# Attention probabilities times values: masked split shared between VectorE and ScalarE, with value differences from GpSimd

A Trainium2 kernel in raw Bass, reviewed for correctness before it was run.

## The reference

~~~python
import jax, jax.numpy as jnp
from jax import lax
import numpy as np
D_MODEL = 1024
BATCH = 1
SEQ = 2048
DEPTH = 1
ATTN_HEADS = 8
ATTN_KV_HEADS = 2
ATTN_HEAD_DIM = 64
ATTN_GROUP = ATTN_HEADS // ATTN_KV_HEADS
WINDOW = 128
ATTN_BLOCK = 128
ROT_DIM = ATTN_HEAD_DIM // 4
ROPE_THETA = 500000.0
ATTN_Q_WIDTH = ATTN_HEADS * ATTN_HEAD_DIM
ATTN_KV_WIDTH = ATTN_KV_HEADS * ATTN_HEAD_DIM
DN_HEADS = 4
DN_KEY_DIM = 128
DN_VAL_DIM = 128
DN_CONV = 4
DN_CHUNK = 64
DN_K_WIDTH = DN_HEADS * DN_KEY_DIM
DN_V_WIDTH = DN_HEADS * DN_VAL_DIM
DN_CONV_DIM = 2 * DN_K_WIDTH + DN_V_WIDTH
MIX_WIDTH = ATTN_Q_WIDTH + DN_V_WIDTH
FFN_HIDDEN = ((-(-8 * D_MODEL // 3) + 255) // 256) * 256
NORM_EPS = 1e-6
IN_SPLIT_SIZES = (ATTN_Q_WIDTH, ATTN_KV_WIDTH, ATTN_KV_WIDTH, DN_CONV_DIM,
                  DN_HEADS, DN_HEADS, DN_V_WIDTH, D_MODEL, D_MODEL)
IN_WIDTH = sum(IN_SPLIT_SIZES)
kernel_name = "hybrid_swa_sink_gdn_swiglu_adaln"
F32 = jnp.float32
def rms_norm(x, gain):
    xf = x.astype(F32)
    y = xf * lax.rsqrt(jnp.mean(xf * xf, axis=-1, keepdims=True) + NORM_EPS)
    return (y * gain.astype(F32)).astype(x.dtype)
def l2_norm(x):
    return x * lax.rsqrt(jnp.sum(x * x, axis=-1, keepdims=True) + NORM_EPS)
def modulate(h, shift, scale):
    return h * (1 + scale[:, None, :]) + shift[:, None, :]
def partial_rope(x, cos, sin):
    half = ROT_DIM // 2
    x1 = x[..., :half].astype(F32)
    x2 = x[..., half:ROT_DIM].astype(F32)
    rot = jnp.concatenate([x1 * cos - x2 * sin, x2 * cos + x1 * sin], axis=-1)
    return jnp.concatenate([rot.astype(x.dtype), x[..., ROT_DIM:]], axis=-1)
def sliding_window_attention(q, k, v, sinks):
    B, S = q.shape[0], q.shape[1]
    nb = S // ATTN_BLOCK
    qb = q.astype(F32).reshape(B, nb, ATTN_BLOCK, ATTN_KV_HEADS, ATTN_GROUP, ATTN_HEAD_DIM)
    def with_prev(t):
        tb = t.astype(F32).reshape(B, nb, ATTN_BLOCK, ATTN_KV_HEADS, ATTN_HEAD_DIM)
        prev = jnp.pad(tb, ((0, 0), (1, 0), (0, 0), (0, 0), (0, 0)))[:, :-1]
        return jnp.concatenate([prev, tb], axis=2)
    kb = with_prev(k)
    vb = with_prev(v)
    s = jnp.einsum('bnqhgd,bnkhd->bnhgqk', qb, kb) * (ATTN_HEAD_DIM ** -0.5)
    qi = jnp.arange(ATTN_BLOCK)[:, None] + ATTN_BLOCK
    kj = jnp.arange(2 * ATTN_BLOCK)[None, :]
    dist = qi - kj
    band = (dist >= 0) & (dist < WINDOW)
    key_pos = jnp.arange(nb)[:, None] * ATTN_BLOCK + kj - ATTN_BLOCK
    valid = band[None] & (key_pos >= 0)[:, None, :]
    s = jnp.where(valid[None, :, None, None], s, -jnp.inf)
    sink = sinks.astype(F32).reshape(ATTN_KV_HEADS, ATTN_GROUP)[None, None, :, :, None, None]
    m = jnp.maximum(jnp.max(s, axis=-1, keepdims=True), sink)
    p = jnp.exp(s - m)
    probs = p / (jnp.sum(p, axis=-1, keepdims=True) + jnp.exp(sink - m))
    o = jnp.einsum('bnhgqk,bnkhd->bnqhgd', probs, vb)
    return o.reshape(B, S, ATTN_Q_WIDTH)
def causal_short_conv(x, w):
    y = lax.conv_general_dilated(x, w, window_strides=(1,), padding=[(DN_CONV - 1, 0)],
                                 dimension_numbers=('NWC', 'WIO', 'NWC'),
                                 feature_group_count=x.shape[-1])
    return jax.nn.silu(y)
def gated_delta_rule(q, k, v, g, beta):
    B, S, H, dk = q.shape
    dv = v.shape[-1]
    n = S // DN_CHUNK
    C = DN_CHUNK
    def chunk(t):
        return t.reshape(B, n, C, H, -1).transpose(0, 1, 3, 2, 4)
    q = chunk(q) * (dk ** -0.5)
    k = chunk(k)
    v = chunk(v)
    g = g.reshape(B, n, C, H).transpose(0, 1, 3, 2)
    beta = beta.reshape(B, n, C, H).transpose(0, 1, 3, 2)
    gc = jnp.cumsum(g, axis=-1)
    incl = jnp.tril(jnp.ones((C, C), dtype=bool))
    strict = jnp.tril(jnp.ones((C, C), dtype=bool), -1)
    decay = jnp.exp(jnp.where(incl, gc[..., :, None] - gc[..., None, :], -jnp.inf))
    kb = k * beta[..., None]
    L = jnp.where(strict, jnp.einsum('bnhid,bnhjd->bnhij', kb, k) * decay, 0.0)
    eye = jnp.eye(C, dtype=F32)
    T = lax.linalg.triangular_solve(L + eye, jnp.broadcast_to(eye, L.shape), left_side=True,
                                    lower=True, unit_diagonal=True)
    u = jnp.einsum('bnhij,bnhjd->bnhid', T, v * beta[..., None])
    w = jnp.einsum('bnhij,bnhjd->bnhid', T, kb * jnp.exp(gc)[..., None])
    a_intra = jnp.einsum('bnhid,bnhjd->bnhij', q, k) * decay
    q_dec = q * jnp.exp(gc)[..., None]
    g_last = gc[..., -1:]
    k_dec = k * jnp.exp(g_last - gc)[..., None]
    chunk_decay = jnp.exp(g_last[..., 0])
    def step(state, xs):
        u_c, w_c, q_c, k_c, a_c, d_c = xs
        v_new = u_c - jnp.einsum('bhcd,bhde->bhce', w_c, state)
        o_c = (jnp.einsum('bhcd,bhde->bhce', q_c, state)
               + jnp.einsum('bhij,bhje->bhie', a_c, v_new))
        state = state * d_c[..., None, None] + jnp.einsum('bhcd,bhce->bhde', k_c, v_new)
        return state, o_c
    xs = (jnp.moveaxis(u, 1, 0), jnp.moveaxis(w, 1, 0), jnp.moveaxis(q_dec, 1, 0),
          jnp.moveaxis(k_dec, 1, 0), jnp.moveaxis(a_intra, 1, 0), jnp.moveaxis(chunk_decay, 1, 0))
    state0 = jnp.zeros((B, H, dk, dv), dtype=F32)
    _, o = lax.scan(step, state0, xs)
    return o.transpose(1, 0, 3, 2, 4).reshape(B, S, H, dv)
def token_mixers(h, positions, w_in, conv_w, q_norm_g, k_norm_g, sinks, a_log, dt_bias,
                 dn_norm_g, w_branch, w_out):
    B, S, _ = h.shape
    split_idx = np.cumsum(IN_SPLIT_SIZES)[:-1].tolist()
    proj = h @ w_in
    aq, ak, av, dn_qkv, dn_b, dn_a, dn_z, gate_a, gate_d = jnp.split(proj, split_idx, axis=-1)
    aq = rms_norm(aq.reshape(B, S, ATTN_HEADS, ATTN_HEAD_DIM), q_norm_g)
    ak = rms_norm(ak.reshape(B, S, ATTN_KV_HEADS, ATTN_HEAD_DIM), k_norm_g)
    av = av.reshape(B, S, ATTN_KV_HEADS, ATTN_HEAD_DIM)
    inv_freq = ROPE_THETA ** (-jnp.arange(0, ROT_DIM, 2, dtype=F32) / ROT_DIM)
    ang = positions.astype(F32)[..., None] * inv_freq
    cos = jnp.cos(ang)[:, :, None, :]
    sin = jnp.sin(ang)[:, :, None, :]
    aq = partial_rope(aq, cos, sin)
    ak = partial_rope(ak, cos, sin)
    o_attn = sliding_window_attention(aq, ak, av, sinks)
    qkv = causal_short_conv(dn_qkv, conv_w)
    dq, dk_, dv_ = jnp.split(qkv, [DN_K_WIDTH, 2 * DN_K_WIDTH], axis=-1)
    dq = l2_norm(dq.reshape(B, S, DN_HEADS, DN_KEY_DIM).astype(F32))
    dk_ = l2_norm(dk_.reshape(B, S, DN_HEADS, DN_KEY_DIM).astype(F32))
    dv_ = dv_.reshape(B, S, DN_HEADS, DN_VAL_DIM).astype(F32)
    beta = jax.nn.sigmoid(dn_b.astype(F32))
    g = -jnp.exp(a_log.astype(F32)) * jax.nn.softplus(dn_a.astype(F32) + dt_bias.astype(F32))
    o_dn = gated_delta_rule(dq, dk_, dv_, g, beta)
    o_dn = rms_norm(o_dn, dn_norm_g) * jax.nn.silu(
        dn_z.astype(F32).reshape(B, S, DN_HEADS, DN_VAL_DIM))
    o_dn = o_dn.reshape(B, S, DN_V_WIDTH)
    y_attn = o_attn.astype(h.dtype) @ w_branch[:ATTN_Q_WIDTH]
    y_dn = o_dn.astype(h.dtype) @ w_branch[ATTN_Q_WIDTH:]
    merged = jax.nn.sigmoid(gate_a) * y_attn + jax.nn.sigmoid(gate_d) * y_dn
    return merged @ w_out
def swiglu(h, w_gate_up, w_down):
    gate, up = jnp.split(h @ w_gate_up, 2, axis=-1)
    return (jax.nn.silu(gate) * up) @ w_down
def setup_inputs(seed: int = 0) -> dict:
    key = jax.random.key(seed)
    ks = jax.random.split(key, 24)
    D = D_MODEL
    def nrm(k, shape, fan_in):
        return jax.random.normal(k, shape, F32) * (fan_in ** -0.5)
    def gain(k, shape):
        return 1.0 + 0.02 * jax.random.normal(k, shape, F32)
    x = jax.random.normal(ks[0], (BATCH, SEQ, D), F32)
    c = jax.random.normal(ks[1], (BATCH, D), F32)
    offset = jax.random.randint(ks[2], (BATCH, 1), 0, 4096, dtype=jnp.int32)
    positions = offset + jnp.arange(SEQ, dtype=jnp.int32)[None, :]
    dt = jnp.exp(jax.random.uniform(ks[13], (DEPTH, DN_HEADS), F32,
                                    jnp.log(0.001), jnp.log(0.1)))
    return {
        "x": x,
        "c": c,
        "positions": positions,
        "ada_w": nrm(ks[3], (DEPTH, D, 6 * D), D),
        "ada_b": 0.01 * jax.random.normal(ks[4], (DEPTH, 6 * D), F32),
        "norm1_g": gain(ks[5], (DEPTH, D)),
        "w_in": nrm(ks[6], (DEPTH, D, IN_WIDTH), D),
        "conv_w": nrm(ks[7], (DEPTH, DN_CONV, 1, DN_CONV_DIM), DN_CONV),
        "q_norm_g": gain(ks[8], (DEPTH, ATTN_HEAD_DIM)),
        "k_norm_g": gain(ks[9], (DEPTH, ATTN_HEAD_DIM)),
        "sinks": 0.5 * jax.random.normal(ks[10], (DEPTH, ATTN_HEADS), F32),
        "a_log": jnp.log(jax.random.uniform(ks[11], (DEPTH, DN_HEADS), F32, 1.0, 16.0)),
        "dt_bias": dt + jnp.log(-jnp.expm1(-dt)),
        "dn_norm_g": gain(ks[12], (DEPTH, DN_VAL_DIM)),
        "w_branch": nrm(ks[14], (DEPTH, MIX_WIDTH, D), ATTN_Q_WIDTH),
        "w_out": nrm(ks[15], (DEPTH, D, D), D),
        "norm2_g": gain(ks[16], (DEPTH, D)),
        "w_gate_up": nrm(ks[17], (DEPTH, D, 2 * FFN_HIDDEN), D),
        "w_down": nrm(ks[18], (DEPTH, FFN_HIDDEN, D), FFN_HIDDEN),
    }
def reference(x, c, positions, ada_w, ada_b, norm1_g, w_in, conv_w, q_norm_g, k_norm_g,
              sinks, a_log, dt_bias, dn_norm_g, w_branch, w_out, norm2_g, w_gate_up, w_down):
    cond = jax.nn.silu(c)
    for l in range(DEPTH):
        mod = cond @ ada_w[l] + ada_b[l]
        shift1, scale1, gate1, shift2, scale2, gate2 = jnp.split(mod, 6, axis=-1)
        h = modulate(rms_norm(x, norm1_g[l]), shift1, scale1)
        x = x + gate1[:, None, :] * token_mixers(
            h, positions, w_in[l], conv_w[l], q_norm_g[l], k_norm_g[l], sinks[l], a_log[l],
            dt_bias[l], dn_norm_g[l], w_branch[l], w_out[l])
        h = modulate(rms_norm(x, norm2_g[l]), shift2, scale2)
        x = x + gate2[:, None, :] * swiglu(h, w_gate_up[l], w_down[l])
    return x
_drawn_inputs = setup_inputs
def setup_inputs(seed=0):
    import zlib
    import numpy as np
    out = dict(_drawn_inputs(seed))
    spreads = {}
    factors = {'ada_b': 3.852,
     'norm1_g': 6.297,
     'q_norm_g': 36.043,
     'k_norm_g': 33.046,
     'sinks': 200.0,
     'dn_norm_g': 22.564,
     'norm2_g': 15.323}
    for name, (base, spread) in spreads.items():
        noise = np.random.default_rng([zlib.crc32(name.encode()), seed]).standard_normal(out[name].shape)
        drawn = base * np.exp(spread * noise) if base else spread * noise
        out[name] = __import__('jax').numpy.asarray(drawn.astype(out[name].dtype))
    for name, factor in factors.items():
        out[name] = (out[name] * factor).astype(out[name].dtype)
    return out
~~~

## The kernel before

This version passed the check below.

Parts that the change does not touch are left out, as marked.

~~~python
import concourse.bass as bass
from concourse import mybir
import numpy as np
P = 128
D = 1024
SEQ = 2048
HEADS, KV_HEADS, HEAD_DIM = 8, 2, 64
GROUP = HEADS // KV_HEADS
ROT = HEAD_DIM // 4
THETA = 500000.0
DN_HEADS, DN_DIM, TAPS = 4, 128, 4
FFN = 2816
EPS = 1e-6
KD = D // P
BLK = 512
NB = SEQ // BLK
NT = BLK // P
QKW = (HEADS + KV_HEADS) * HEAD_DIM
ATW = QKW + KV_HEADS * HEAD_DIM
DNT = 3 * DN_HEADS
NFT = FFN // P
FFN_GROUPS = ((0, 8), (8, 8), (16, 6))
HALO = TAPS - 1
PAIRS = tuple(i + GROUP * a for i in range(GROUP) for a in range(KV_HEADS))
BASE = 32
NBASE = P // BASE
NC = NT * DN_HEADS
GROUPS = P // 32
GCK = 32 + NC
C_DN = ATW
C_BA = C_DN + DNT * P
C_Z = C_BA + 2 * DN_HEADS
C_GA = C_Z + DN_HEADS * DN_DIM
C_GD = C_GA + D
U_BA = 0
U_DN = U_BA + 1
U_AT = U_DN + DNT
U_Z = U_AT + 2 * (ATW // 256)
U_GATE = U_Z + 4
U_BRANCH = U_GATE + 2 * KD
U_OUT = U_BRANCH + KD
U_FFN = U_OUT + 8
U_PER = U_FFN + 2 * NFT + 8 * len(FFN_GROUPS)
RING = 3
assert U_PER % RING == 0 and U_PER == 123
UW = 1024
J_BA = 0
J_DN = J_BA + 2
J_AT = J_DN + DNT
J_Z = J_AT + 2 * 3
J_GATE = J_Z + 4
J_BRANCH = J_GATE + 2 * KD
J_OUT = J_BRANCH + 2 * KD
J_FFN = J_OUT + 8
J_PER = J_FFN + 2 * NFT + 8 * len(FFN_GROUPS)
assert J_PER % 4 == 0
LAST = NB - 1
NEXT = 0
SQUARE_AT = {2: (0,), 3: (1,), 4: (2,), 5: (3,), 6: (4, 5), 7: (6, 7)}
SCALE_AT = {2: (0,), 3: (1, 2), 4: (3, 4), 5: (5, 6), 6: (7,)}
# ... lines 61 to 97 left out
UNITS, BANKS = sequence()
def emptied(b, j, who):
    return BANKS[:b * J_PER + j].count(who)
def last_uses():
# ... lines 102 to 110 left out
LAST_USE, HALVES = last_uses()
ADA_FIRST, ADA_TURNS = 4, 12
ADA_PIECE = (2, 0, 3, 1) + tuple(range(4, 12))
ADA_ROWS = (0, 1, 2, 3, 8, 9)
ADA_SUMS = (4, 5, 6, 7, 10, 11)
ADA_BUFFER = (0, 1, 2, 3, 0, 1, 0, 1, 0, 1, 4, 4)
ADA_LANDED = (16, 16, 16, 16, 48, 48, 80, 80, 112, 112, 32, 64)
ADA_BANK = (2, 3, 2, 3, 2, 2, 2, 2, 2, 3, 2, 3)
ADA_ISSUE = {4: (4,), 7: (5,), 19: (6,), 21: (7,), U_OUT + 6: (8,), U_OUT + 8: (9,), U_FFN + 8: (10,), U_FFN + 16: (11,)}
# ... lines 120 to 124 left out
def layer_program(nc, x, cond, pos, ada_w, ada_bc, g1, g2, qkg, sinks, a_log, dt_bias, conv_w,
                  dn_g, w_ba_cols, wstream, out):
    fp32, fp32r, i8, i32 = mybir.dt.float32, mybir.dt.float32r, mybir.dt.int8, mybir.dt.int32
    ALU, ACT, AX = mybir.AluOpType, mybir.ActivationFunctionType, mybir.AxisListType
# ... lines 129 to 174 left out
    HW = [P, DN_HEADS, P]
# ... lines 176 to 224 left out
    tri = sb("tri", [P, P])
    gtm = sb("gtm", [P, P])
    ones = sb("ones", [P, P])
    ident_r = sb("ident_r", [P, P], fp32r)
# ... lines 229 to 235 left out
    m_prev = sb("m_prev", [P, P], i8)
    gains = sb("gains", [P, 2, HEAD_DIM])
    cosb = sb("cosb", [P, SEQ // P, ROT // 2])
    sinb = sb("sinb", [P, SEQ // P, ROT // 2])
    taps = sb("taps", [P, DNT, TAPS])
    mod_a = sb("mod_a", [P, 2, KD])
    mod_b = sb("mod_b", [P, 2, KD])
    mod_g = sb("mod_g", [P, 2, KD])
    nrm_g = sb("nrm_g", [P, 2, KD])
    cbias = sb("cbias", [P, 6, KD])
    dng = sb("dng", [P, 1])
    halo = sb("halo", [P, DNT, HALO])
    state = sb("state", HW)
    kT = [sb(f"kT{k}", [P, P]) for k in range(2)]
    v_prev = sb("v_prev", [P, KV_HEADS * HEAD_DIM])
    neg_first = sb("neg_first", [P, 1])
    minus_half = sb("minus_half", [P, 16])
    plus_half = sb("plus_half", [P, DN_HEADS])
    minus_one = sb("minus_one", [P, DN_HEADS])
    of_32 = sb("of_32", [P, 1])
    cs = sb("cs", [P, KD])
    dtb = sb("dtb", [P, DN_HEADS])
    nea = sb("nea", [P, DN_HEADS])
    al = sb("al", [P, DN_HEADS])
    snk = sb("snk", [P, HEADS])
    TH = [P, NT, DN_HEADS]
    g_e, g_b, g_nb, g_a, g_y, g_l, g_c, g_r, g_g, g_egc, g_dl, g_ed, g_ngc, g_negc, g_br, g_nbr, g_qe = [
        sb(f"g_{n}", TH) for n in ("e", "b", "nb", "a", "y", "l", "c", "r", "g", "egc", "dl", "ed", "ngc", "negc", "br",
                                   "nbr", "qe")]
    gcs = sb("gcs", [P, 2, NT, DN_HEADS])
    a_ss, a_rs = sb("a_ss", [P, HEADS + KV_HEADS]), sb("a_rs", [P, HEADS + KV_HEADS])
    a_mx, a_sm = sb("a_mx", [P, HEADS]), sb("a_sm", [P, HEADS])
    d_ss, d_rt = sb("d_ss", [P, 2 * DN_HEADS]), sb("d_rt", [P, DN_HEADS])
# ... lines 269 to 271 left out
    NPOS = SEQ // P
# ... lines 273 to 277 left out
    park_nt, park_at, park_kd, park_vr, image_t, image_u = [
        nc.dram_tensor(f"scratch_{n}", (P, NC, P), fp32, kind="Internal").ap()
        for n in ("nt", "at", "kd", "vr", "t", "u")]
    gb = nc.alloc_psum_tensor("gb", [P, 4 * 512], fp32)
    mb = nc.alloc_psum_tensor("mb", [P, 4 * 512], fp32)
# ... lines 283 to 290 left out
    def ada_total(turn):
        return ada_sum[:, turn % 3, :] if turn < 8 else ada_late[:, turn % 2, :]
    def halves(old):
        return mb[:, 0:1024].rearrange("p (b w n) -> p b w n", b=2, w=4)[:, :, 2 * old:2 * old + 2, :]
    def by_parity(ap):
# ... lines 296 to 304 left out
    def over_heads(ap, n=4):
        return ap.unsqueeze(2).to_broadcast([P, n, P])
    def each_head(ap, n=4):
        return ap.unsqueeze(1).to_broadcast([P, n, P])
    def sig(name, per, before=0):
        return Signal(nc.alloc_semaphore(name), per, before)
# ... lines 311 to 315 left out
    a_evac, v_evac = nc.alloc_semaphore("a_evac"), nc.alloc_semaphore("v_evac")
    conv_done = sig("conv_done", DNT)
    silu_done = sig("silu_done", DNT, 2)
    n_sq, n_scaled, n_high, n_ready = [sig(f"n_{s}", 2 * KD, KD) for s in ("sq", "scaled", "high", "ready")]
    n_added = sig("n_added", 2 * (KD - 1), KD - 1)
    n_stat, n_ms, n_pow, n_spread = [sig(f"n_{s}", 2, 1) for s in ("stat", "ms", "pow", "spread")]
    x_loaded = sig("x_loaded", 64, 16)
    x1_loaded = sig("x1_loaded", 16)
    x1_out, x1_done = sig("x1_out", KD), sig("x1_done", KD)
    stored = sig("stored", 64, 64)
    ba_evac, ba_turned = sig("ba_evac", 1), sig("ba_turned", 1)
    g_exp, g_add, g_abs, g_y1, g_ln, g_ready, g_sums, g_cp, g_diff, g_all = [
        sig(f"s_g_{s}", 1) for s in ("exp", "add", "abs", "y1", "ln", "ready", "sums", "cp", "diff", "all")]
    gc_rows, gc_spread, gc_high, gc_ready = [sig(s, 1) for s in ("gc_rows", "gc_spread", "gc_high", "gc_ready")]
    at_squared, at_ssq, at_rstd, qk_ready, qk_turned, qT_ready = [
        sig(s, NT) for s in ("at_squared", "at_ssq", "at_rstd", "qk_ready", "qk_turned", "qT_ready")]
    scores, own_copied = [sig(s, 2 * NT) for s in ("scores", "own_copied")]
    maxed, exped, probs_ready = [sig(s, 2 * NT) for s in ("maxed", "exped", "probs_ready")]
    probs_turned, probsT_ready = sig("probs_turned", 2 * NT), sig("probsT_ready", 2 * NT)
    attn_out, attn_saved = sig("attn_out", NT), sig("attn_saved", NT)
    tok_turned, d_sq, d_ssq, d_root, vr_ready, kd_ready, masked, gram, decays, f_ready, q_decayed = [
        sig(s, NT) for s in ("tok_turned", "d_sq", "d_ssq", "d_root", "vr_ready", "kd_ready", "masked", "gram", "decays",
                             "f_ready", "q_decayed")]
    parked = [sig(f"parked{k}", 128) for k in range(2)]
    gathered, imaged_t, imaged_u, first_t, first_u = [
        sig(s, 16 * NBASE) for s in ("gathered", "imaged_t", "imaged_u", "first_t", "first_u")]
    begun, inverted, transposed = sig("begun", 1), sig("inverted", 1), sig("transposed", 1)
    summed = sig("summed", 2 * NT)
    tri_loaded = [sig(f"tri_loaded{k}", 96) for k in range(2)]
    vr_loaded, ak_loaded = sig("vr_loaded", 64), sig("ak_loaded", 128)
    x_prod, x_ready, y_prod, t_merged, ks_prod, r_ready, x2_prod, x2_ready, up_prod, u_merged = [
        sig(s, NT) for s in ("x_prod", "x_ready", "y_prod", "t_merged", "ks_prod", "r_ready", "x2_prod", "x2_ready",
                             "up_prod", "u_merged")]
    z_prod, v_ready, kv_prod, s_ready = (sig("z_prod", NT), sig("v_ready", NT), sig("kv_prod", NT), sig("s_ready", NT, 1))
# ... lines 350 to 354 left out
    consts_in, cond_in, pool_set, pos_in, picks_set, picks_summed, w_ba_in = [
        nc.alloc_semaphore(s) for s in ("consts_in", "cond_in", "pool_set", "pos_in", "picks_set", "picks_summed", "w_ba_in")]
    ada_in = [nc.alloc_semaphore(f"ada_in{k}") for k in range(5)]
    c_silu, ada_rows, ada_kept, ada_done, ada_prod, ada_read, ang_done, sin_done, nea_exp = [
        nc.alloc_semaphore(s) for s in ("c_silu", "ada_rows", "ada_kept", "ada_done", "ada_prod", "ada_read", "ang_done",
                                        "sin_done", "nea_exp")]
    zeroed = nc.alloc_semaphore("zeroed")
    ada_half = [nc.alloc_semaphore(f"ada_half{k}") for k in range(4)]
    x_half = nc.alloc_semaphore("x_half")
    alone = nc.alloc_semaphore("alone")
    N_CONSTS, N_COND = 6, 4
# ... lines 366 to 370 left out
    with nc.Block() as block:
        @block.sync
        def _(sp):
# ... lines 374 to 400 left out
            def load_later(turn):
# ... lines 402 to 406 left out
                if turn == 8:
                    sp.wait_ge(v_evac, emptied(0, J_OUT, "V"))
                if turn == 10:
                    sp.wait_ge(n_scaled.sem, n_scaled.at(0, KD))
# ... lines 411 to 431 left out
            def write_images(b):
# ... lines 433 to 447 left out
                load_image(0, image_u, lc_u)
            def load_image(t, image, tile):
                sp.dma_start(tile[t % 2][:, :, :], image[:, heads_of(t), :]).then_inc(tri_loaded[t % 2].sem, 16)
            def load_key_part(t):
                sp.dma_start(lc_nt[t % 2][:, :, :], park_nt[:, heads_of(t), :]).then_inc(tri_loaded[t % 2].sem, 16)
# ... lines 453 to 460 left out
            for b in range(NB):
                for u in range(U_PER):
# ... lines 463 to 493 left out
                    if b < LAST and u in (U_BRANCH + 3, U_BRANCH + 4):
                        if u == U_BRANCH + 3:
                            sp.wait_ge(kv_prod.sem, kv_prod.at(b, NT))
                        for k in (0, 2):
                            part = slice(4 * (u - U_BRANCH - 3) + k, 4 * (u - U_BRANCH - 3) + k + 2)
                            sp.dma_start(xs[:, part, :], x_t[b + 1, :, part, :]).then_inc(x_loaded.sem, 16)
                    if b == 0 and u == U_DN + 9:
                        clear_images()
# ... lines 502 to 505 left out
        def _(pool):
# ... lines 507 to 524 left out
            keep(ident[:, :], [[-1, P]], 0, 1, ALU.is_equal)
            keep(tri[:, :], [[1, P]], 0, -1)
            keep(gtm[:, :], [[-1, P]], -1, 1)
            keep(m_prev[:, :], [[1, P]], -1, -1)
            pool.drain().then_inc(pool_set, 1)
            def power(dst, src, width, ready, value, done):
                pool.wait_ge(ready.sem, value)
                pool.tensor_tensor(dst, src, minus_half[:, 0:width], ALU.pow).then_inc(done.sem, 1)
            power(n_rs[:, :], n_ss[:, :], NT, n_ms, 1, n_pow)
            for b in range(NB):
                def key_root(t):
                    pool.wait_ge(d_ssq.sem, d_ssq.at(b, t + 1))
                    pool.tensor_tensor(d_rt[:, :], d_ss[:, 4:8], plus_half[:, :], ALU.pow).then_inc(d_root.sem, 1)
                def attention_power(t):
                    power(a_rs[:, :], a_ss[:, :], HEADS + KV_HEADS, at_ssq, at_ssq.at(b, t + 1), at_rstd)
                for t in range(NT):
                    key_root(t)
                def invert_sum(t, g):
                    a_sum = a_sm[:, 4 * g:4 * g + 4]
                    pool.wait_ge(exped.sem, exped.at(b, 2 * t + g + 1))
                    pool.tensor_tensor(a_sum, a_sum, minus_one[:, :], ALU.pow).then_inc(summed.sem, 1)
                def out_power(c):
                    power(o_rs[:, :], o_ss[:, :], DN_HEADS, o_ssq, o_ssq.at(b, c + 1), o_rstd)
                attention_power(0)
                for t in range(NT):
                    invert_sum(t, 0)
                    invert_sum(t, 1)
                    if t < 2:
                        attention_power(t + 1)
                    if t == 1:
                        attention_power(3)
                    if t >= 2:
                        out_power(t - 2)
                for c in (2, 3):
                    out_power(c)
                for i in range(2 if b < NB - 1 else 1):
                    power(n_rs[:, :], n_ss[:, :], NT, n_ms, n_ms.at(b, i + 1), n_pow)
        @block.scalar
        def _(act):
            act.wait_ge(cond_in, 16 * N_COND)
            act.activation(cs[:, :], cs[:, :], ACT.Silu).then_inc(c_silu, 1)
# ... lines 566 to 571 left out
            def split(b, u):
# ... lines 573 to 576 left out
                unit_used(b, u - RING)
                act.activation(w_hi[s][:, :], w_raw[s][:, :], ACT.Copy).then_inc(w_high.sem, 1)
            def norm_squares(b, which, k, x_tile):
                if k == 0 and which >= 0:
# ... lines 581 to 588 left out
            def store_tiles(b, c):
                part = slice(2 * c, 2 * c + 2)
                act.wait_ge(x1_done.sem, x1_done.at(b, 2 * c + 2))
                act.dma_start(out_t[b, :, part, :], x1[:, part, :]).then_inc(stored.sem, 16)
            act.wait_ge(pool_set, 1)
            act.activation(ident_r[:, :], ident[:, :], ACT.Copy)
# ... lines 595 to 598 left out
            def keep_rows(turn):
                act.wait_ge(ada_rows, ADA_ROWS.index(turn) + 1)
                if turn == 3:
                    act.wait_ge(ada_prod, 1)
                act.activation(ada_total(turn), ada_bank(turn), ACT.Copy).then_inc(ada_kept, 1)
            keep_rows(0)
            act.wait_ge(x_half, 16)
# ... lines 606 to 627 left out
            def channel_out(b, c):
                act.wait_ge(full.sem, full.at(b, j_dn(b, c) + 1))
                act.activation(qkv[:, c, HALO:], bank(j_dn(b, c)), ACT.Copy).then_inc(a_evac, 1)
            for b in range(NB):
                if b:
                    split(b, u_ba(b) + 2)
                act.wait_ge(full.sem, full.at(b, j_ba(b) + 2))
                act.activation(ba_sb[:, :], bank(j_ba(b)), ACT.Copy).then_inc(a_evac, 2)
                ba = mb[:, 0:NT * 8].rearrange("p (t n) -> p t n", t=NT)
                sums = mb[:, 512:512 + 32].rearrange("p (a t h) -> p a t h", a=2, t=NT)
                for c in range(DNT + 1):
# ... lines 639 to 657 left out
                    if c == 9:
                        act.wait_ge(g_sums.sem, g_sums.at(b, 1))
                        act.activation(gcs[:, :, :, :], sums, ACT.Copy).then_inc(g_cp.sem, 1)
                        act.activation(g_egc[:, :, :], sums[:, 0], ACT.Exp)
                        act.activation(g_dl[:, :, :], sums[:, 1], ACT.Exp)
                    if c == 11:
                        act.wait_ge(g_diff.sem, g_diff.at(b, 1))
                        act.activation(g_ed[:, :, :], g_r[:, :, :], ACT.Exp).then_inc(g_all.sem, 1)
                        act.wait_ge(gc_spread.sem, gc_spread.at(b, 1))
                        act.activation(gc_diag[:, :, :], gc_full[:, :, :], ACT.Copy).then_inc(gc_high.sem, 1)
                def token_out(c):
                    j = J_AT + 2 * c
                    act.wait_ge(full.sem, full.at(b, j + 2))
                    act.activation(proj[:, :, c * 256:c * 256 + 256], pair(j), ACT.Copy).then_inc(a_evac, 2)
                def z_out(c):
                    j = J_Z + 2 * c
                    act.wait_ge(full.sem, full.at(b, j + 2))
                    act.activation(z_act[:, :, c * 256:c * 256 + 256], pair(j), ACT.Silu).then_inc(a_evac, 2)
                def squares(t):
                    act.activation(at_sq[:, :], proj[:, t, 0:QKW], ACT.Square).then_inc(at_squared.sem, 1)
                def features(t):
                    act.wait_ge(tok_turned.sem, tok_turned.at(b, t + 1))
# ... lines 680 to 719 left out
                def keep_qk(t):
                    act.wait_ge(qk_turned.sem, qk_turned.at(b, t + 1))
                    act.activation(qT[:, :, :], m(0), ACT.Copy)
                    act.activation(kT[t % 2][:, :], m(1)[:, 0, :], ACT.Copy).then_inc(qT_ready.sem, 1)
                def own_scores(t, g):
                    act.wait_ge(scores.sem, scores.at(b, 2 * t + g + 1))
                    act.activation(by_parity(sc[:, 4 * g:4 * g + 4, 0:P]), halves(0), ACT.Copy).then_inc(own_copied.sem, 1)
                def exponentials(t, g):
                    act.wait_ge(maxed.sem, maxed.at(b, 2 * t + g + 1))
                    for h in range(4 * g, 4 * g + 4):
                        last = act.activation(sc[:, h, :], sc[:, h, :], ACT.Exp, bias=a_mx[:, h:h + 1],
                                              accum_out=a_sm[:, h:h + 1])
                    last.then_inc(exped.sem, 1)
                def normalise(t, g):
                    act.wait_ge(summed.sem, summed.at(b, 2 * t + g + 1))
                    for h in range(4 * g, 4 * g + 4):
                        last = act.activation(sc[:, h, 0:P], sc[:, h, 0:P], ACT.Copy, scale=a_sm[:, h:h + 1])
                    last.then_inc(probs_ready.sem, 1)
                def begin_inverse():
                    act.wait_ge(f_ready.sem, f_ready.at(b, NT))
                    flat = inv_c[:, :, :].rearrange("p r c -> p (r c)")
                    act.activation(inv_c[:, :, :], ones[0:NBASE * NC, 0:BASE].unsqueeze(1).to_broadcast([NBASE * NC, BASE, BASE]),
                                   ACT.Copy, scale=0.0)
                    act.drain()
                    act.activation(flat[:, 0:BASE * BASE:BASE + 1], ones[0:NBASE * NC, 0:BASE], ACT.Copy).then_inc(begun.sem, 1)
                def end_inverse():
                    act.wait_ge(inverted.sem, inverted.at(b, 1))
                    act.activation(nt_c[:, :, :], inv_c[:, :, :].rearrange("p r c -> p c r"), ACT.Copy
                                   ).then_inc(transposed.sem, 1)
                def attention_out(t):
                    act.wait_ge(attn_out.sem, attn_out.at(b, t + 1))
                    act.activation(oT[:, 0:4, t * P:t * P + P], m(0), ACT.Copy).then_inc(attn_saved.sem, 1)
                def gate_out(i):
                    act.wait_ge(full.sem, full.at(b, J_GATE + i + 1))
                    act.activation(gates[:, i, :], bank(J_GATE + i), ACT.Copy).then_inc(a_evac, 1)
                def keep_x(t):
                    act.wait_ge(x_prod.sem, x_prod.at(b, t + 1))
                    act.activation(block_of(lc_x, 1, 0, BASE), block_of(chain(t), 1, 0, BASE), ACT.Copy)
                    act.activation(block_of(lc_x, 3, 2, BASE), block_of(chain(t), 3, 2, BASE), ACT.Copy
                                   ).then_inc(x_ready.sem, 1)
                def keep_x2(t):
                    act.wait_ge(x2_prod.sem, x2_prod.at(b, t + 1))
                    act.activation(block_of(lc_x, 1, 0, 64), block_of(chain(t), 1, 0, 64), ACT.Copy).then_inc(x2_ready.sem, 1)
                def new_values(t):
                    act.wait_ge(z_prod.sem, z_prod.at(b, t + 1))
# ... lines 765 to 770 left out
                def delta_out(t):
                    act.wait_ge(o_turned.sem, o_turned.at(b, t + 1))
                    act.activation(oT[:, 4:8, t * P:t * P + P], m(3), ACT.Copy, scale=dng[:, 0:1]).then_inc(dn_saved.sem, 1)
                def split_gate(g):
                    split(b, U_GATE + g + 2)
                for t in range(2):
                    g = 4 * t
                    split_gate(g)
                    keep_qk(t)
                    if t == 0:
                        begin_inverse()
                    own_scores(t, 0)
                    split_gate(g + 1)
                    exponentials(t, 0)
                    own_scores(t, 1)
                    normalise(t, 0)
                    gate_out(g)
                    squares(t + 1)
                    exponentials(t, 1)
                    normalise(t, 1)
                    split_gate(g + 2)
                    gate_out(g + 1)
                    if t == 1:
                        end_inverse()
                    split_gate(g + 3)
                    gate_out(g + 2)
                    attention_out(t)
                    gate_out(g + 3)
                act.wait_ge(at_ssq.sem, at_ssq.at(b, 3))
                squares(3)
                for t in (2, 3):
                    g, c = 4 + 2 * t, t - 2
                    split_gate(g)
                    keep_qk(t)
                    keep_x(c)
                    own_scores(t, 0)
                    gate_out(g)
                    keep_x2(c)
                    own_scores(t, 1)
                    for half in range(2):
                        exponentials(t, half)
                    normalise(t, 0)
                    new_values(c)
                    normalise(t, 1)
                    if c:
                        delta_out(c - 1)
                    split_gate(g + 1)
                    out_squares(c)
                    gate_out(g + 1)
                    attention_out(t)
                split_gate(12)
                keep_x(2)
                keep_x2(2)
                delta_out(1)
                gate_out(12)
                keep_x(3)
                new_values(2)
                split_gate(13)
                out_squares(2)
                keep_x2(3)
                act.activation(oA_hi[:, :, :], oT[:, 0:4, :], ACT.Copy).then_inc(oT_high.sem, 1)
                gate_out(13)
                split_gate(14)
# ... lines 834 to 841 left out
                act.drain()
                act.activation(oD_hi[:, :, :], oT[:, 4:8, :], ACT.Copy).then_inc(oT_high.sem, 1)
                for i in range(KD + 1):
                    if i < KD:
# ... lines 846 to 848 left out
                    if i:
                        act.wait_ge(mg_full.sem, mg_full.at(b, i))
                        act.activation(mg_hi[:, i - 1, :], br_m[(i - 1) % 2][:, :], ACT.Copy).then_inc(mg_high.sem, 1)
                    if b < LAST:
                        for k in SQUARE_AT.get(i, ()):
# ... lines 854 to 874 left out
                for gi, (u0, j0, f0, count) in enumerate(ffn_places(b)):
                    for f in range(count + 1):
                        if f < count:
                            split(b, u0 + 2 * f + 2)
                            split(b, u0 + 2 * f + 3)
                            act.wait_ge(full.sem, full.at(b, j0 + 2 * f + 1))
                            act.activation(hs[f % 2][:, :], bank(j0 + 2 * f), ACT.Silu).then_inc(a_evac, 1)
                        if f:
                            if f == 1 and gi:
                                act.wait_ge(full.sem, full.at(b, j0))
                            act.wait_ge(v_evac, emptied(b, j0 + 2 * f, "V"))
                            act.activation(hid_hi[:, f - 1, :], hf[(f - 1) % 2][:, :], ACT.Copy
                                           ).then_inc(hid_high.sem, 1)
# ... lines 888 to 893 left out
        def _(dve):
            TWO_PI = 2 * np.pi
            T1, T2 = 6.25, 17.0 / 512.0
            T3 = TWO_PI - T1 - T2
            HALF = ROT // 2
            freq = (np.float32(THETA) ** (-np.arange(0, ROT, 2, dtype=np.float32) / np.float32(ROT))).astype(np.float32)
            MAGIC = float(1.5 * 2 ** 23)
# ... lines 901 to 943 left out
            def norm_low(b, which, mod, k, hi, lo):
                dve.wait_ge(n_high.sem, n_high.at(b, KD * which + k + 1))
                dve.scalar_tensor_tensor(lo[:, k, :], nf[:, k % 2, :], mod_b[:, mod, k:k + 1],
                                         hi[:, k, :].bitcast(fp32), ALU.add, ALU.subtract).then_inc(n_ready.sem, 1)
            dve.wait_ge(pool_set, 1)
            dve.memset(g_wide[:, :], 0.0)
# ... lines 950 to 1018 left out
            NH = HEADS + KV_HEADS
# ... lines 1020 to 1050 left out
            for b in range(NB):
# ... lines 1052 to 1084 left out
                def gates_4():
                    dve.wait_ge(g_cp.sem, g_cp.at(b, 1))
                    dve.tensor_scalar(g_ngc[:, :, :], gcs[:, 0], -1.0, None, ALU.mult)
                    dve.tensor_tensor(g_r[:, :, :], gcs[:, 1], gcs[:, 0], ALU.subtract).then_inc(g_diff.sem, 1)
                    dve.wait_ge(gc_rows.sem, gc_rows.at(b, 1))
                    dve.tensor_tensor(gc_full[:, :, :], m(2)[0:GCK, 0:1, :].to_broadcast([GCK, DN_HEADS, P]),
# ... lines 1091 to 1097 left out
                for c in range(DNT):
# ... lines 1099 to 1102 left out
                    if c == 8:
                        dve.wait_ge(stored.sem, stored.at(b, 0))
                        dve.tensor_copy(qkv[:, 8:DNT, 0:HALO], halo[:, 8:DNT, :])
                        dve.drain()
                    dve.wait_ge(a_evac, emptied(b, j_dn(b, c) + 1, "A"))
                    dve.wait_ge(silu_done.sem, silu_done.at(b, c - 1))
                    dve.tensor_copy(halo[:, c, :], qkv[:, c, BLK:BLK + HALO])
# ... lines 1110 to 1180 left out
                        if g:
                            dve.drain()
                        dve.tensor_scalar(by_parity(prev_sc[:, :, :]), older, neg_first[:, 0:1], None, ALU.add)
                        dve.drain()
                        older = by_parity(prev_sc[:, :, :])
                    dve.copy_predicated(out=by_parity(sc[:, 4 * g:4 * g + 4, 0:P]),
                                        mask=m_prev[:, :].unsqueeze(1).unsqueeze(1).to_broadcast([P, 2, 2, P]),
                                        data=older)
                    dve.drain()
                    dve.tensor_reduce(a_mx[:, 4 * g:4 * g + 4], sc[:, 4 * g:4 * g + 4, :], AX.X, ALU.max)
                    dve.drain()
                    dve.tensor_scalar(a_mx[:, 4 * g:4 * g + 4], a_mx[:, 4 * g:4 * g + 4], -1.0, None, ALU.mult
                                      ).then_inc(maxed.sem, 1)
                def split_probs(t, g):
                    dve.wait_ge(probs_turned.sem, probs_turned.at(b, 2 * t + g + 1))
                    dve.tensor_tensor(pT[g][0][:, :, :], m(g), each_head(tri[:, :]), ALU.mult)
                    dve.tensor_tensor(pT[g][1][:, :, :], m(g), each_head(gtm[:, :]), ALU.mult).then_inc(probsT_ready.sem, 1)
                def sweep(c):
                    n, w = BASE - 1 - c, c + 1
                    step = tmp_c[:, 0:n * w].rearrange("p (r c) -> p r c", c=w)
                    dve.drain()
                    dve.tensor_tensor(step, nt_c[:, c, c + 1:BASE].unsqueeze(2).to_broadcast([NBASE * NC, n, w]),
                                      inv_c[:, c:c + 1, 0:w].to_broadcast([NBASE * NC, n, w]), ALU.mult)
                    dve.drain()
                    return dve.tensor_tensor(inv_c[:, c + 1:BASE, 0:w], inv_c[:, c + 1:BASE, 0:w], step, ALU.add)
                def sweeps(first, count):
                    for c in range(first, first + count):
                        last = sweep(c)
                    if first + count == BASE - 1:
                        last.then_inc(inverted.sem, 1)
                def merge_t(t):
                    dve.wait_ge(y_prod.sem, y_prod.at(b, t + 1))
# ... lines 1213 to 1322 left out
                for i in range(KD + 1):
# ... lines 1324 to 1333 left out
                    if i:
                        dve.wait_ge(mg_high.sem, mg_high.at(b, i))
                        dve.tensor_tensor(mg_lo[:, i - 1, :], br_m[(i - 1) % 2][:, :], mg_hi[:, i - 1, :].bitcast(fp32),
                                          ALU.subtract).then_inc(mg_ready.sem, 1)
                    if b < LAST:
                        for k in SQUARE_AT.get(i - 1, ()):
# ... lines 1340 to 1380 left out
                for gi, (u0, j0, f0, count) in enumerate(ffn_places(b)):
                    for f in range(count + 1):
                        if f < count:
# ... lines 1384 to 1386 left out
                            dve.wait_ge(full.sem, full.at(b, j0 + 2 * f + 2))
                            dve.wait_ge(a_evac, emptied(b, j0 + 2 * f + 1, "A"))
                            dve.tensor_tensor(hf[f % 2][:, :], bank(j0 + 2 * f + 1), hs[f % 2][:, :], ALU.mult
                                              ).then_inc(v_evac, 1)
                        if f:
                            dve.wait_ge(hid_high.sem, hid_high.at(b, f0 + f))
                            dve.tensor_tensor(hid_lo[:, f - 1, :], hf[(f - 1) % 2][:, :], hid_hi[:, f - 1, :].bitcast(fp32),
                                              ALU.subtract).then_inc(hid_ready.sem, 1)
                        if b == 0 and gi == 0 and f in (3, 6):
                            ada_sums(9 + f // 3)
# ... lines 1397 to 1406 left out
        def _(pe):
# ... lines 1408 to 1450 left out
            def free_bank(b, j):
                g = b * J_PER + j - 4
                if g >= 0:
                    pe.wait_ge(a_evac if BANKS[g] == "A" else v_evac, emptied(0, g + 1, BANKS[g]))
            def by_feature(b, u, j, hi, lo, kk=range(KD), first=0, count=None):
                s, n = u % RING, 3 * len(kk)
# ... lines 1457 to 1491 left out
            def turn_qk(b, t):
                pe.wait_ge(qk_ready.sem, qk_ready.at(b, t + 1))
                for h in range(4):
                    pe.transpose(m(0)[:, h, :], qk[:, h * P:h * P + P], ident[:, :])
                pe.transpose(m(1)[:, 0, :], qk[:, HEADS * HEAD_DIM:QKW], ident[:, :]).then_inc(qk_turned.sem, 1)
            for b in range(NB):
                def feature_pair(u, j, hi, lo, kk, ready, steps=1):
# ... lines 1499 to 1523 left out
                for c in range(2, DNT):
                    feature_unit(u_dn(b, c), j_dn(b, c), h_hi, h_lo)
                    if c == 2:
                        pe.wait_ge(a_evac, emptied(b, j_ba(b) + 2, "A"))
                        pe.sem_inc(alone, 1)
                        for t in range(NT):
                            last = pe.matmul(mb[:, t * 8:t * 8 + 8], ba_sb[:, t * P:t * P + P], gather8[:, :], start=True, stop=True)
                        last.then_inc(ba_turned.sem, 1)
                    if c == 8:
# ... lines 1533 to 1535 left out
                        pe.matmul(mb[:, 528:544], ones[:, :], g2d, start=True, stop=True).then_inc(g_sums.sem, 1)
                        pe.matmul(m(2)[0:GCK, 0, :], g_wide[:, :], tri[:, :], start=True, stop=True).then_inc(gc_rows.sem, 1)
                def token_half(u, j, half):
                    last = by_token(b, u + half, j, half, h_hi, h_lo)
# ... lines 1540 to 1599 left out
                def score(t, g):
                    if g:
                        pe.wait_ge(maxed.sem, maxed.at(b, 2 * t + 1))
                    else:
                        pe.wait_ge(qT_ready.sem, qT_ready.at(b, t + 1))
                    for old, keys in enumerate((kT[t % 2], kT[(t + 1) % 2])):
                        for a in range(2):
                            for parity in range(2):
                                rows = slice(64 * parity, 64 * parity + 64)
                                last = pe.matmul(m(parity)[:, 2 * old + a, :], qT[rows, 2 * g + a, :], keys[rows, :],
                                                 start=True, stop=True)
                    last.then_inc(scores.sem, 1)
                def turn_probs(t):
                    pe.wait_ge(maxed.sem, maxed.at(b, 2 * t + 2))
                    for g in range(2):
                        pe.wait_ge(probs_ready.sem, probs_ready.at(b, 2 * t + g + 1))
                        for h in range(4):
                            last = pe.transpose(m(g)[:, h, :], sc[:, 4 * g + h, 0:P], ident[:, :])
                        last.then_inc(probs_turned.sem, 1)
                def attend(t):
                    for g in range(2):
                        pe.wait_ge(probsT_ready.sem, probsT_ready.at(b, 2 * t + g + 1))
                        for part, tile in enumerate((t, t - 1)):
                            for kv in range(KV_HEADS):
                                v = (proj[:, tile, QKW + 64 * kv:QKW + 64 * kv + 64] if tile >= 0
                                     else v_prev[:, 64 * kv:64 * kv + 64])
                                o_ap = m(0)[64 * kv:64 * kv + 64, 2 * g:2 * g + 2, :]
                                last = pe.matmul(o_ap, v, pT[g][part][:, kv::2, :], start=(part == 0), stop=(part == 1))
                    last.then_inc(attn_out.sem, 1)
                def each(out, lhs, rhs, done):
                    for h in range(DN_HEADS):
                        last = pe.matmul(out[:, h, :], lhs(h), rhs(h), start=True, stop=True)
                    last.then_inc(done.sem, 1)
                def level_x(t):
                    if t < 2:
                        pe.wait_ge(s_ready.sem, s_ready.at(b, t))
                    if t == 3:
                        pe.wait_ge(u_merged.sem, u_merged.at(b, t))
                    if t == 0 and b == 0:
                        pe.wait_ge(ada_read, 8)
                    pe.wait_ge(tri_loaded[t % 2].sem, tri_loaded[t % 2].at(b, 48 * (t // 2 + 1)))
# ... lines 1641 to 1818 left out
def kernel(x, c, positions, ada_w, ada_b, norm1_g, w_in, conv_w, q_norm_g, k_norm_g, sinks, a_log, dt_bias,
# ... lines 1820 to 1870 left out
    for name, a in ins.items():
        a = arr(a)
        arrays[f"in_{name}"] = a
        args.append(nc.dram_tensor(f"in_{name}", a.shape, mybir.dt.from_np(a.dtype), kind="ExternalInput").ap())
    args.append(nc.dram_tensor("out_0", (NB, KD, P, BLK), mybir.dt.float32, kind="ExternalOutput").ap())
# ... lines 1876 to 1879 left out
~~~

## The change

The transposed probabilities used to be multiplied on VectorE by two complementary masks, one product for the current tile's values and one for the previous tile's. The new form uses `tri + gtm = 1`: the output becomes `(V_t - V_{t-1})` against the `tri`-masked probabilities plus `V_{t-1}` against the whole probabilities. VectorE keeps one masked product, ScalarE makes a plain copy of the PSUM bank, and GpSimd forms the value difference in a two-slot buffer `v_step`. The aim is to take one full-bank pass per head group off VectorE.

~~~diff
--- before.py
+++ after.py
@@ -247,8 +247,9 @@
     halo = sb("halo", [P, DNT, HALO])
     state = sb("state", HW)
     kT = [sb(f"kT{k}", [P, P]) for k in range(2)]
     v_prev = sb("v_prev", [P, KV_HEADS * HEAD_DIM])
+    v_step = [sb(f"v_step{k}", [P, KV_HEADS * HEAD_DIM]) for k in range(2)]
     neg_first = sb("neg_first", [P, 1])
     minus_half = sb("minus_half", [P, 16])
     plus_half = sb("plus_half", [P, DN_HEADS])
     minus_one = sb("minus_one", [P, DN_HEADS])
@@ -330,9 +331,10 @@
     at_squared, at_ssq, at_rstd, qk_ready, qk_turned, qT_ready = [
         sig(s, NT) for s in ("at_squared", "at_ssq", "at_rstd", "qk_ready", "qk_turned", "qT_ready")]
     scores, own_copied = [sig(s, 2 * NT) for s in ("scores", "own_copied")]
     maxed, exped, probs_ready = [sig(s, 2 * NT) for s in ("maxed", "exped", "probs_ready")]
-    probs_turned, probsT_ready = sig("probs_turned", 2 * NT), sig("probsT_ready", 2 * NT)
+    probs_turned, probsT_ready, probsT_whole = [sig(s, 2 * NT) for s in ("probs_turned", "probsT_ready", "probsT_whole")]
+    v_stepped = sig("v_stepped", NT)
     attn_out, attn_saved = sig("attn_out", NT), sig("attn_saved", NT)
     tok_turned, d_sq, d_ssq, d_root, vr_ready, kd_ready, masked, gram, decays, f_ready, q_decayed = [
         sig(s, NT) for s in ("tok_turned", "d_sq", "d_ssq", "d_root", "vr_ready", "kd_ready", "masked", "gram", "decays",
                              "f_ready", "q_decayed")]
@@ -544,10 +546,20 @@
                     pool.wait_ge(exped.sem, exped.at(b, 2 * t + g + 1))
                     pool.tensor_tensor(a_sum, a_sum, minus_one[:, :], ALU.pow).then_inc(summed.sem, 1)
                 def out_power(c):
                     power(o_rs[:, :], o_ss[:, :], DN_HEADS, o_ssq, o_ssq.at(b, c + 1), o_rstd)
+                def value_step(t):
+                    if t >= 2:
+                        pool.wait_ge(attn_out.sem, attn_out.at(b, t - 1))
+                    elif b:
+                        pool.wait_ge(attn_out.sem, attn_out.at(b - 1, t + 3))
+                    if t == 0:
+                        pool.wait_ge(a_evac, emptied(b, J_Z, "A"))
+                    old = proj[:, t - 1, QKW:ATW] if t else v_prev[:, :]
+                    pool.tensor_tensor(v_step[t % 2][:, :], proj[:, t, QKW:ATW], old, ALU.subtract).then_inc(v_stepped.sem, 1)
                 attention_power(0)
                 for t in range(NT):
+                    value_step(t)
                     invert_sum(t, 0)
                     invert_sum(t, 1)
                     if t < 2:
                         attention_power(t + 1)
@@ -734,8 +746,11 @@
                     act.wait_ge(summed.sem, summed.at(b, 2 * t + g + 1))
                     for h in range(4 * g, 4 * g + 4):
                         last = act.activation(sc[:, h, 0:P], sc[:, h, 0:P], ACT.Copy, scale=a_sm[:, h:h + 1])
                     last.then_inc(probs_ready.sem, 1)
+                def whole_probs(t, g):
+                    act.wait_ge(probs_turned.sem, probs_turned.at(b, 2 * t + g + 1))
+                    act.activation(pT[g][1][:, :, :], m(g), ACT.Copy).then_inc(probsT_whole.sem, 1)
                 def begin_inverse():
                     act.wait_ge(f_ready.sem, f_ready.at(b, NT))
                     flat = inv_c[:, :, :].rearrange("p r c -> p (r c)")
                     act.activation(inv_c[:, :, :], ones[0:NBASE * NC, 0:BASE].unsqueeze(1).to_broadcast([NBASE * NC, BASE, BASE]),
@@ -787,8 +802,10 @@
                     gate_out(g)
                     squares(t + 1)
                     exponentials(t, 1)
                     normalise(t, 1)
+                    whole_probs(t, 0)
+                    whole_probs(t, 1)
                     split_gate(g + 2)
                     gate_out(g + 1)
                     if t == 1:
                         end_inverse()
@@ -811,8 +828,10 @@
                         exponentials(t, half)
                     normalise(t, 0)
                     new_values(c)
                     normalise(t, 1)
+                    whole_probs(t, 0)
+                    whole_probs(t, 1)
                     if c:
                         delta_out(c - 1)
                     split_gate(g + 1)
                     out_squares(c)
@@ -1192,10 +1211,9 @@
                     dve.tensor_scalar(a_mx[:, 4 * g:4 * g + 4], a_mx[:, 4 * g:4 * g + 4], -1.0, None, ALU.mult
                                       ).then_inc(maxed.sem, 1)
                 def split_probs(t, g):
                     dve.wait_ge(probs_turned.sem, probs_turned.at(b, 2 * t + g + 1))
-                    dve.tensor_tensor(pT[g][0][:, :, :], m(g), each_head(tri[:, :]), ALU.mult)
-                    dve.tensor_tensor(pT[g][1][:, :, :], m(g), each_head(gtm[:, :]), ALU.mult).then_inc(probsT_ready.sem, 1)
+                    dve.tensor_tensor(pT[g][0][:, :, :], m(g), each_head(tri[:, :]), ALU.mult).then_inc(probsT_ready.sem, 1)
                 def sweep(c):
                     n, w = BASE - 1 - c, c + 1
                     step = tmp_c[:, 0:n * w].rearrange("p (r c) -> p r c", c=w)
                     dve.drain()
@@ -1618,12 +1636,15 @@
                         last.then_inc(probs_turned.sem, 1)
                 def attend(t):
                     for g in range(2):
                         pe.wait_ge(probsT_ready.sem, probsT_ready.at(b, 2 * t + g + 1))
-                        for part, tile in enumerate((t, t - 1)):
+                        pe.wait_ge(probsT_whole.sem, probsT_whole.at(b, 2 * t + g + 1))
+                        if g == 0:
+                            pe.wait_ge(v_stepped.sem, v_stepped.at(b, t + 1))
+                        v_old = proj[:, t - 1, QKW:ATW] if t else v_prev[:, :]
+                        for part, values in enumerate((v_step[t % 2][:, :], v_old)):
                             for kv in range(KV_HEADS):
-                                v = (proj[:, tile, QKW + 64 * kv:QKW + 64 * kv + 64] if tile >= 0
-                                     else v_prev[:, 64 * kv:64 * kv + 64])
+                                v = values[:, 64 * kv:64 * kv + 64]
                                 o_ap = m(0)[64 * kv:64 * kv + 64, 2 * g:2 * g + 2, :]
                                 last = pe.matmul(o_ap, v, pT[g][part][:, kv::2, :], start=(part == 0), stop=(part == 1))
                     last.then_inc(attn_out.sem, 1)
                 def each(out, lhs, rhs, done):
~~~

## The check

The check is the build for the chip, then a run in the instruction-level simulator with its race detector on. The run must end, and the outputs must be finite and agree with the reference within bounds. The ways it can end:

A. it passes
B. a data race: two accesses to the same memory (SBUF, PSUM or DRAM) that nothing orders, a PSUM bank conflict among them
C. a semaphore race: a wait that different increments can meet, or an increment or clear that is not ordered with a wait and can change what the wait sees
D. deadlock or hang: instructions wait on each other for ever, whether the build finds the cycle, the simulator stops, or the run times out
E. NaN or inf turns up in an output or on the way
F. wrong values: finite, but they differ from the reference by more than the check allows
G. a read of memory that was never written or still holds another tile's data, or an access out of bounds
H. the build refuses the kernel: no space, an operand or instruction that the hardware rules do not allow, or a check of the builder such as low-precision accumulation
I. the chip stops the program with an error

## The review, before the run

**PSUM banks m(0) and m(1), the riskiest place.** `whole_probs(t, g)` on ScalarE and `split_probs(t, g)` on VectorE both wait for `probs_turned.at(b, 2 * t + g + 1)`, and both then read all 128 partitions of `m(g)`. Nothing orders the two reads. Neither writes the bank, so there is no ordinary data race. The Trainium skill's PSUM page, however, counts a ScalarE read against a VectorE read of one bank and quadrant as a collision. A detector that flags read against read would stop here. One that needs a write in the pair would not. No visible line of the earlier kernel has such an unordered pair, so its pass does not settle the point.

Writes after these reads are ordered. `attend` writes `m(0)` for g = 0 only after `probsT_ready` and `probsT_whole` both reach 2t+1. It waits for both at 2t+2 before g = 1, so both readers of `m(1)` are finished before PE moves on. While PE writes `m(0)` for g = 0, the other engines can only still be in `m(1)`.

**Deadlock on ScalarE.** ScalarE now blocks on `turn_probs(t)`, which needs `maxed` at 2t+2 and both `probs_ready` counts. Both `normalise` calls precede `whole_probs`, so the direct wait is met.
- For t < 2, units up to gate g+3 are already split, since `split_gate(g + 1)` splits gate unit g+3. `gate_out(g)` is also done. PE can therefore run its gate units up to g+3 before `turn_probs`.
- For t = 3, `delta_out(0)` now comes after the new wait. If PE needed `dn_saved` for m(3) before `turn_probs(3)`, there would be a cycle. That PE order is not shown, so this stays a residual doubt.

**GpSimd order.** `value_step(t)` for t >= 2 waits for `attn_out.at(b, t - 1)`, which means `attend(t-2)` is done. That is the last reader of `v_step[t % 2]`. For b > 0, t = 0 waits for count 3 of the previous block (`attend(2)`) and t = 1 for count 4 (`attend(3)`). Both are right. The Pool work that `attend(t-2)` needs, such as `invert_sum` and `value_step` of trip t-2, is earlier in the Pool program, so there is no cycle.

**proj and v_prev.** At t = 0 Pool waits for `emptied(b, J_Z, "A")`, which covers all three `token_out` calls. Columns 640 to 767 of every tile are then in place.
- The next block's overwrite of `proj` is ordered through `v_stepped`, `attend(3)`, `attn_out` and `attention_out(3)`.
- The `v_prev` refresh is not shown. It must read `proj` tile 3 before the next `token_out` overwrites it, so the same `a_evac` wait orders the refreshed value for Pool. The initial zeros were already needed by the old `attend(0)`.

**pT reuse.** `whole_probs(t, g)` overwrites `pT[g][1]`, last read by `attend(t-1)`. ScalarE has already passed `attention_out(t-1)`. `attend` waits for both producers before reading.

**Counts.** `probsT_whole` gets 2 increments × 4 tiles = 8 per block, matching `2 * NT`. `v_stepped` gets 4, matching `NT`. `probsT_ready` still gets 8, now from the single remaining product. Each new semaphore has one incrementing engine.

**Shapes and space.** `values[:, 64 * kv:64 * kv + 64]` is [128, 64], and the rhs `kv::2` slice and the output are unchanged. The start flags per quadrant are also unchanged: part 0 starts and part 1 accumulates. GpSimd touches only SBUF. The new tiles cost 2 × 512 B = 1 KiB per partition. The hidden allocations prevent a full sum, so a small risk remains.

**Numerics.** The identity is exact apart from fp32 rounding of the difference and the re-addition, about 1e-7 of |V|. For the very first tile `v_prev` is zero, so the result equals the old one. The unmasked probabilities are finite and normalised.

Least trusted: the unordered reads of `m(g)` by ScalarE and VectorE. The lean towards a pass rests on the detector needing a write in a conflicting pair.

A 53%, B 26%, C 2%, D 8%, E 1%, F 3%, G 2%, H 4%, I 1%

Forecast: A.

## The result

The version failed with a data race.

~~~text
PsumBankConflict: PSUM bank conflict (core 0): DVE READ(mb) and the earlier Activation READ(mb) both use PSUM bank 4, partitions 0-31, and nothing orders them: the earlier instruction is Activation instruction #163 and engine DVE is only synchronized with Activation instructions through #154. Two engines may not access one 2048-byte PSUM bank within the same 32-partition quadrant at the same time, reads included and whether or not their bytes overlap (here partitions 0-127 on Activation and 0-127 on DVE): the bank is one single-ported RAM per partition and the hardware does not arbitrate. On trn2 the NEFF runs to completion and NRT reports TRAINIUM_NC_ERROR_TYPE_PSUM_COLLISION (NRT_EXEC_COMPLETED_WITH_ERR, code 1004), a colliding read can return corrupted data and a colliding Activation or DVE write is mostly dropped; measured for every pairing of a PE write, an Activation read or write and a DVE read or write in one block, clean across quadrants and across banks. Order the two with a semaphore wait, or put them on different banks. (neuron-cc's scheduler fences such pairs, in a pass concourse does not run; Tile serializes the accesses to each PSUM bank.)
Prior Instruction I-2135 : ACT Activation wait:S[probs_turned]>=1 out=[dt.float32@pT01_93_set:[[512, 128], [1, 512]]] in=[dt.float32@mb_set:[[2048, 128], [1, 512]], 0, 1, 0] func=ActivationFunctionType.Copy  update:S[probsT_whole]++1
Current Instruction I-6162 : DVE TensorTensor wait:S[probs_turned]>=1 out=[dt.float32@pT00_92_set:[[512, 128], [1, 512]]] in=[dt.float32@mb_set:[[2048, 128], [1, 512]], dt.float32@tri_138_set:[[128, 128], [0, 4], [1, 128]]] op=AluOpType.mult  update:S[probsT_ready]++1
~~~

## The repair

A later version passed the same check. Against the failing version:

~~~diff
--- before.py
+++ after.py
@@ -1205,20 +1205,21 @@
                     dve.copy_predicated(out=by_parity(sc[:, 4 * g:4 * g + 4, 0:P]),
                                         mask=m_prev[:, :].unsqueeze(1).unsqueeze(1).to_broadcast([P, 2, 2, P]),
                                         data=older)
                     dve.drain()
                     dve.tensor_reduce(a_mx[:, 4 * g:4 * g + 4], sc[:, 4 * g:4 * g + 4, :], AX.X, ALU.max)
                     dve.drain()
                     dve.tensor_scalar(a_mx[:, 4 * g:4 * g + 4], a_mx[:, 4 * g:4 * g + 4], -1.0, None, ALU.mult
                                       ).then_inc(maxed.sem, 1)
                 def split_probs(t, g):
-                    dve.wait_ge(probs_turned.sem, probs_turned.at(b, 2 * t + g + 1))
-                    dve.tensor_tensor(pT[g][0][:, :, :], m(g), each_head(tri[:, :]), ALU.mult).then_inc(probsT_ready.sem, 1)
+                    dve.wait_ge(probsT_whole.sem, probsT_whole.at(b, 2 * t + g + 1))
+                    dve.tensor_tensor(pT[g][0][:, :, :], pT[g][1][:, :, :], each_head(tri[:, :]), ALU.mult
+                                      ).then_inc(probsT_ready.sem, 1)
                 def sweep(c):
                     n, w = BASE - 1 - c, c + 1
                     step = tmp_c[:, 0:n * w].rearrange("p (r c) -> p r c", c=w)
                     dve.drain()
                     dve.tensor_tensor(step, nt_c[:, c, c + 1:BASE].unsqueeze(2).to_broadcast([NBASE * NC, n, w]),
                                       inv_c[:, c:c + 1, 0:w].to_broadcast([NBASE * NC, n, w]), ALU.mult)
                     dve.drain()
                     return dve.tensor_tensor(inv_c[:, c + 1:BASE, 0:w], inv_c[:, c + 1:BASE, 0:w], step, ALU.add)
                 def sweeps(first, count):
~~~

## Why

**The fault.** The change gives each transposed probability bank two readers on different engines, both released by the same semaphore value.

ScalarE runs `act.wait_ge(probs_turned.sem, probs_turned.at(b, 2 * t + g + 1))` and then `act.activation(pT[g][1][:, :, :], m(g), ACT.Copy)`. VectorE runs `dve.wait_ge(probs_turned.sem, probs_turned.at(b, 2 * t + g + 1))` and then `dve.tensor_tensor(pT[g][0][:, :, :], m(g), each_head(tri[:, :]), ALU.mult)`. Each wait orders its engine after PE's transposes. Neither orders the two engines against each other.

**How the message arises.** Both reported instructions carry `wait:S[probs_turned]>=1`. With `2 * t + g + 1 = 1` this is b = 0, t = 0, g = 0, the first trip. The outputs agree: `pT01` is `pT[0][1]` and `pT00` is `pT[0][0]`. Bank 4 fits as well, because `gb` takes four banks of 512 fp32 and `mb` follows it.

In code order on ScalarE, `normalise(t, 0)` comes first, then `gate_out(g)`, `squares(t + 1)`, `exponentials(t, 1)`, `normalise(t, 1)`, and only then `whole_probs(t, 0)`. PE's transposes for g = 0 wait for `maxed` of both groups, which VectorE raises itself, and for `probs_ready` of g = 0, which ScalarE raises at the end of `normalise(t, 0)`. Waiting for `probs_turned` therefore tells VectorE about ScalarE's past, not about the copy that follows. The tool says this in numbers: the copy is Activation instruction #163, and VectorE is synchronized only through #154.

Both reads cover partitions 0-127 and 512 fp32, so they meet in all four quadrants. Neither is a write. The checker objects all the same: "reads included and whether or not their bytes overlap". The Trainium skill's PSUM page gives the same rule for a ScalarE read beside a VectorE read. The same two lines recur for both values of g, 4 tiles and 4 blocks, 32 pairs in all; the tool stopped at one, and no printed line orders the others, though VectorE's calls of `split_probs` are not printed.

The earlier kernel was free of this because `split_probs` made both products on VectorE, one after the other in one queue.

**The repair.** `dve.wait_ge(probsT_whole.sem, probsT_whole.at(b, 2 * t + g + 1))` puts VectorE after ScalarE's copy. The product then takes `pT[g][1][:, :, :]` from SBUF in place of `m(g)`. ScalarE is now the only engine that reads the bank there. This is a cure, since the conflicting access is gone.

The new wait does two jobs: it orders VectorE after the copy and makes the SBUF read valid. The wait alone, with `m(g)` still read, should also order the two bank reads (not run). The SBUF operand without the wait would read `pT[g][1]` unordered with its writer (not run).

The new read of `pT[g][1]` is safe against the next tile's overwrite. ScalarE reaches that overwrite only after `attention_out(t-1)`, which waits for `attn_out`. PE raises `attn_out` after its waits for `probsT_ready`, which the VectorE product increments. PE's own wait for `probsT_whole` in `attend` is now implied by `probsT_ready`, and is harmless.

**What has nothing to do with it.** `v_step`, `value_step`, `v_stepped`, the new operands in `attend` and the positions of `whole_probs` are unchanged by the repair, and the repaired version passed. That run covers the value identity, the counts and the added blocking of ScalarE.

**Not settled.** Which instruction #154 is cannot be read off with certainty. Nothing shown says whether the repaired version is faster than the one before the change.

## On a chip

It can fail there: the Trainium skill's PSUM page reports that overlapping ScalarE and VectorE reads of one bank and quadrant raise `PSUM_COLLISION`, end with status 1004 and mostly return wrong data, and the tool message says that colliding reads can be corrupted. One semaphore value releases both reads here, so they can overlap, but harm needs the two to coincide in time and no chip run is shown.

## The review in hindsight

The review found the exact pair, said that "Nothing orders the two reads", and recalled that the chip counts read against read as a collision. It then chose A with B at 26%.

The step that went wrong is "The lean towards a pass rests on the detector needing a write in a conflicting pair." Nothing in the code or in the cited rule supports a checker narrower than the hardware rule. The rule the review had just stated names this very pairing as measured, so the finding already stood before any guess about the detector. Its remark that the earlier kernel's pass "does not settle the point" was sound, but it left the question open and gave no ground for leaning to a pass.

The code was enough: two waits with the same semaphore and value, on two engines, each followed by a full read of `m(g)`, and no wait between them. Looking for a line that closes this suspicion finds none among those printed.

The rest held. The `pT` reuse, the `value_step` counts, the PE writes after both readers and the numerics were judged safe, and the repaired version, which changes nothing but `split_probs`, passed. The residual doubt about a deadlock over `delta_out(0)` was closed by the same run.

## What to carry to other kernels

When work on a PSUM bank is divided between ScalarE and VectorE, look for an ordering between the two engines themselves, direct or through a third; a common wait on PE's write orders neither against the other. Reads count as much as writes, per 2 KiB bank and 32-partition quadrant, whatever bytes are touched. One division to consider lets one engine evacuate the bank to SBUF and the other wait for that copy and read the SBUF tile; then check that PE's next write to the bank waits for the evacuation, and that the SBUF tile is not overwritten before the second engine has read it.
